# Decoder layer with paged latent attention, depthwise convolution and routed experts

A Trainium2 kernel in raw Bass, and a series of changes to it. Each change is traced through the code, then its result is given.

Each engine runs its own instruction queue inside one block, and semaphores raised by transfers and instructions order them. The sync queue loads `X`, the weights and, through `load_pages`, the cache pages of eight decode sequences, which alternate between `ck[0]` and `ck[1]`. For each sequence the tensor engine transposes eight pages and forms keys and scores in PSUM, the scalar engine copies, squares and exponentiates, and the vector engine sums squares, scales scores and adds convolution taps to `acc`. The Pool engine squares the rope columns into `sqr` and multiplies the decode windows of `glu` by the taps into `s_prod`. Prompt attention, the merge of both branches, routing and the expert loop follow.

## The inputs

The reference program's inputs, by name, type and shape:

~~~text
x_prompt: float32 [1, 256, 1024]
x_sample: float32 [8, 8, 1024]
cache_kv_latent: float32 [1, 81, 128, 256]
cache_k_rope: float32 [1, 81, 128, 32]
state_conv: float32 [1, 8, 30, 512]
page_table: int32 [8, 8]
norm_mix: float32 [1, 1024]
w_in: float32 [1, 1024, 1696]
norm_q_lat: float32 [1, 384]
w_uq: float32 [1, 384, 8, 96]
norm_kv_lat: float32 [1, 256]
w_ukv: float32 [1, 256, 8, 128]
norm_qk_q: float32 [1, 80]
norm_qk_k: float32 [1, 80]
conv_w: float32 [1, 31, 512]
conv_b: float32 [1, 512]
conv_ln_g: float32 [1, 512]
conv_ln_b: float32 [1, 512]
norm_out_conv: float32 [1, 512]
norm_out_attn: float32 [1, 512]
w_out: float32 [1, 1024, 1024]
norm_ffn: float32 [1, 1024]
w_router: float32 [1, 1024, 32]
b_router: float32 [1, 32]
w_gate_up: float32 [1, 32, 1024, 2048]
b_gate_up: float32 [1, 32, 2048]
w_down: float32 [1, 32, 1024, 1024]
b_down: float32 [1, 32, 1024]
~~~

## The kernel

This version passes the check below. Parts that the changes do not touch are left out, as marked.

~~~python
import concourse.bass as bass
from concourse import mybir
from concourse.alu_op_type import AluOpType as ALU
from contextlib import ExitStack
F32 = mybir.dt.float32
I32 = mybir.dt.int32
U32 = mybir.dt.uint32
ACT = mybir.ActivationFunctionType
X_AXIS = mybir.AxisListType.X
D = 1024
KD = D // 128
SEQ, DEC_B, DEC_T = 256, 8, 8
NS = DEC_B * DEC_T
T = SEQ + NS
CHUNKS = [(0, 128), (128, 128), (256, NS)]
ORDER = (2, 0, 1)
NC = len(CHUNKS)
DC = 512
CC = DC // 128
W = 31
H, DN, DR, DV = 8, 64, 32, 64
DQ = DN + DR
QL, KVL = 384, 256
D_IN = 2 * DC + QL + KVL + DR
PAGE, PAGES = 128, 8
POOL_PAGES = 81
NE, TOPK = 32, 4
DE = 1024
LIMIT, ALPHA = 7.0, 1.702
EPS = 1e-6
SCALE = DQ ** -0.5
BIG = 4096.0
SLOTS = 64
OVER = 20
OVER_W = 64
ITEMS = NE + OVER_W
MAX_ITER = (NE + OVER) // 2
ONE, LAT = DR, DR + 4
CROW = LAT + KVL
SEG = W + DEC_T
SEG0 = W - 1 + SEQ
GLU_W = SEG0 + DEC_B * SEG
C_ID, C_UP, C_ONE, C_CAUS, C_IOTA, C_PIDX, C_EPS, C_ONE0 = 0, 128, 256, 384, 768, 832, 833, 834
C_W = 834 + 64
def decoder_layer(nc, ins, consts, outs):
# ... lines 46 to 52 left out
    with ctx:
        arena_w = 16384 + 8192 + 3072 + 13568 + 8544
        sb = ctx.enter_context(nc.sbuf_tensor("arena", [128, arena_w], F32))
        def view(off, *dims, rows=128):
            n = 1
            for d in dims:
                n *= d
            v = sb[0:rows, off:off + n]
            if len(dims) == 2:
                v = v.rearrange("p (a b) -> p a b", a=dims[0])
            if len(dims) == 3:
                v = v.rearrange("p (a b c) -> p a b c", a=dims[0], b=dims[1])
            return v
        def own(name, shape, dt=F32):
            return ctx.enter_context(nc.sbuf_tensor(name, shape, dt))
        R_GU, R_DN = 0, 16384
        R_X = R_DN + 8192
        R_W = R_X + 3072
        R_M = R_W + 13568
        gu_ring = view(R_GU, KD, 2 * DE)
        dn_ring = view(R_DN, KD, D)
        X = view(R_X, NC, D)
        o = R_GU
        def take(n):
            nonlocal o
            o += n
            return o - n
# ... lines 80 to 90 left out
        R_U = take(2304)
# ... lines 92 to 146 left out
        R_C = take(CC * GLU_W)
# ... lines 148 to 155 left out
        GT = view(take(384), 384)
# ... lines 157 to 196 left out
        gate4 = own("gate4", [128, NC, TOPK])
        gsum = own("gsum", [128, NC])
        tab_f = own("tab_f", [1, 80])
        tab = own("tab", [1, 80], I32)
        st6 = own("st6", [128, 6])
        mv = own("mv", [128, NC, 2])
        PS = [ctx.enter_context(nc.psum_tensor(f"bank{i}", [128, 512], F32)) for i in range(8)]
        sems = {}
        def S(name):
            if name not in sems:
                sems[name] = ctx.enter_context(nc.semaphore(name))
            return sems[name]
        def bc(ap, shape, axis):
            return ap.unsqueeze(axis).broadcast_to(shape)
        def page_count(n, t):
            return (n - t) * (16 * PAGES) + 32 * PAGES
        def windows(c):
            v = glu[:, c, SEG0:GLU_W].rearrange("p (s u) -> p s u", u=SEG)[:, :, 0:DEC_T]
            return bass.AP(v.tensor, v.offset, [list(d) for d in v.ap] + [[1, W]])
        block = ctx.enter_context(nc.Block())
        @block.sync
        def _(sp):
            sp.dma_start(X[:, 0:2, :], x_prompt[0].rearrange("(c p) d -> p c d", p=128)).then_inc(S("x_in"), 16)
            sp.dma_start(X[0:NS, 2, :], x_sample.rearrange("b t d -> (b t) d")).then_inc(S("x_in"), 16)
            for cols, arrived in ((slice(2 * DC, D_IN), "win_in"), (slice(0, 2 * DC), "winc_in")):
                for kk in range(2):
                    sp.dma_start(win[:, 4 * kk:4 * kk + 4, cols],
                                 w_in[0, 512 * kk:512 * kk + 512, cols].rearrange("(k p) n -> p k n", p=128)).then_inc(S(arrived), 16)
            w4 = w_ukv[0].rearrange("(l p) h d -> l p h d", p=128)
            for l in range(2):
                sp.dma_start(wk[:, l, :].rearrange("p (h d) -> p h d", h=H), w4[l][:, :, 0:DN]).then_inc(S("wkv_in"), 16)
                sp.dma_start(wv[:, l, :].rearrange("p (h d) -> p h d", h=H), w4[l][:, :, DN:128]).then_inc(S("wkv_in"), 16)
            sp.dma_start(wuq, w_uq[0].rearrange("(k p) h d -> p k (h d)", p=128)).then_inc(S("wuq_in"), 16)
            def load_pages(n, t, first):
                if not first:
                    sp.wait_ge(S("ck_used"), n - 1)
                for j in range(PAGES):
                    page = sp.value_load(pt_sb[0:1, bass.ds(n * PAGES + j, 1)], min_val=0, max_val=POOL_PAGES - 1)
                    sp.dma_start(ck[t][:, j, LAT:CROW],
                                 cache_kv[0, bass.ds(page, 1)].rearrange("a p c -> p (a c)")).then_inc(S(f"ck_in{t}"), 16)
                    sp.dma_start(ck[t][:, j, 0:DR],
                                 cache_kr[0, bass.ds(page, 1)].rearrange("a p c -> p (a c)")).then_inc(S(f"ck_in{t}"), 16)
            sp.wait_ge(S("pt_in"), 16)
            sp.wait_ge(S("proj_done"), 3 + 2 * CC)
            load_pages(0, 0, True)
            load_pages(1, 1, True)
            sp.dma_start(wout, w_out[0].rearrange("(k p) n -> p k n", p=128)).then_inc(S("wout_in"), 16)
            def gu_slot(e, j):
                sp.dma_start(gu_ring[:, 2 * j:2 * j + 2, :],
                             w_gate_up[0, bass.ds(e, 1), 256 * j:256 * j + 256]
                             .rearrange("a (k p) n -> p k (a n)", p=128)).then_inc(S(f"gu_in{j}"), 16)
            def dn_slot(e, j):
                sp.dma_start(dn_ring[:, 4 * j:4 * j + 4, :],
                             w_down[0, bass.ds(e, 1), 512 * j:512 * j + 512]
                             .rearrange("a (k p) n -> p k (a n)", p=128)).then_inc(S(f"dn_in{j}"), 16)
            def bias_row(e, t):
                sp.dma_start(bias[t][0:1, :], b_gate_up[0, bass.ds(e, 1), :]).then_inc(S(f"bias_in{t}"), 16)
            with sp.Fori(1, 4) as i:
                load_pages(2 * i, 0, False)
                load_pages(2 * i + 1, 1, False)
            sp.wait_ge(S("ck_used"), DEC_B)
            sp.dma_start(lng, conv_ln_g[0:1].partition_broadcast(128)).then_inc(S("ln_in"), 16)
# ... lines 259 to 267 left out
            def item(n, e, t):
                if isinstance(n, int) and n < 2:
                    pass
                else:
                    sp.wait_ge(S(f"bias_used{t}"), (n - t) // 2 if isinstance(n, int) else n_half[0])
                bias_row(e, t)
                for j in range(4):
                    sp.wait_ge(S(f"gu_used{j}" if j < 3 else "gu_done"), n)
                    gu_slot(e, j)
                for j in range(2):
                    sp.wait_ge(S("dn_used0" if j == 0 else "dn_done"), n)
                    dn_slot(e, j)
            n_half = [None]
# ... lines 281 to 299 left out
        def _(pool):
            pool.dma_start(pt_sb[:], page_table.rearrange("(a b) p -> a (b p)", a=1)).then_inc(S("pt_in"), 16)
            for t in (ss, rs):
                pool.memset(t[:], 0.0)
            pool.memset(cw[:, W * CC:32 * CC], 0.0).then_inc(S("zeroed"), 1)
            for t in (m1, dg, pn, qrT):
                pool.memset(t[:], 0.0)
# ... lines 307 to 321 left out
            pool.dma_start(br[:], b_router[0:1].partition_broadcast(128)).then_inc(S("wr_in"), 16)
            pool.dma_start(conv_s[0, :, 0:W - 1 - DEC_T, :], state_conv[0, :, DEC_T:W - 1, :]).then_inc(S("out"), 16)
            pool.wait_ge(S("x_T"), 6)
            pool.memset(glu[:, :, 0:W - 1], 0.0)
            pool.memset(glu[:, :, SEG0:GLU_W].rearrange("p c (s u) -> p c s u", u=SEG)[:, :, :, SEG - 1:SEG], 0.0)
            pool.memset(acc, 0.0).then_inc(S("conv_zero"), 1)
            pool.wait_ge(S("proj_done"), 3 + 2 * CC)
            pool.memset(ck[0][:, :, ONE:LAT], 1.0)
            pool.memset(ck[1][:, :, ONE:LAT], 1.0).then_inc(S("ck_ones"), 1)
            pool.wait_ge(S("ckv_done"), 3)
            pool.dma_start(lat_p[0, 0].rearrange("(c p) d -> p c d", p=128), ckv[:, 0:2, LAT:CROW]).then_inc(S("out"), 16)
            pool.dma_start(rope_p[0, 0].rearrange("(c p) d -> p c d", p=128), ckv[:, 0:2, 0:DR]).then_inc(S("out"), 16)
            pool.dma_start(lat_s[0].rearrange("b t d -> (b t) d"), ckv[0:NS, 2, LAT:CROW]).then_inc(S("out"), 16)
            pool.dma_start(rope_s[0].rearrange("b t d -> (b t) d"), ckv[0:NS, 2, 0:DR]).then_inc(S("out"), 16)
            pool.wait_ge(S("snew"), 1)
            v = snew[0:NS].rearrange("p (s h q) -> p s h q", s=8, h=8)
            pool.affine_select(out=v, in_=v, compare_op=ALU.is_ge, fill=-1e30, base=0,
                               pattern=[[-8, 8], [0, 8], [0, 8]], channel_multiplier=1).then_inc(S("snew_m"), 1)
            pool.wait_ge(S("snew_m"), 1)
            pool.affine_select(out=v, in_=v, compare_op=ALU.is_ge, fill=-1e30, base=0,
                               pattern=[[8, 8], [0, 8], [1, 8]], channel_multiplier=-1).then_inc(S("snew_m"), 1)
            def rope_squares(n, t, first):
                pool.wait_ge(S(f"ck_in{t}"), page_count(n, t))
                if not first:
                    pool.wait_ge(S("rss_done"), n)
                pool.tensor_tensor(sqr[:], ck[t][:, :, 0:DR], ck[t][:, :, 0:DR], ALU.mult).then_inc(S("sqr"), 1)
            rope_squares(0, 0, True)
            pool.wait_ge(S("q_ss"), NC)
            pool.wait_ge(S("k_ss"), NC)
            pool.wait_ge(S("glu"), CC)
            for c in range(CC):
                if c:
                    pool.wait_ge(S("s_sum"), c)
                pool.tensor_tensor(s_prod.rearrange("p (s q) j -> p s q j", s=DEC_B), windows(c),
                                   cw[:, 0:W * CC].rearrange("p (j c) -> p c j", c=CC)[:, c, :].unsqueeze(1).unsqueeze(1)
                                   .broadcast_to([128, DEC_B, DEC_T, W]), ALU.mult).then_inc(S("s_prod"), 1)
            pool.wait_ge(S("rows_ev"), 1)
            for b in range(DEC_B):
                pool.dma_start(conv_s[0, b, W - 1 - DEC_T:W - 1, :], row_out[8 * b:8 * b + 8, :]).then_inc(S("out"), 16)
            pool.dma_start(conv_p[0, 0], row_out2[0:W - 1, :]).then_inc(S("out"), 16)
            with pool.Fori(0, 3) as i:
                rope_squares(2 * i + 1, 1, False)
                rope_squares(2 * i + 2, 0, False)
            rope_squares(7, 1, False)
            pool.wait_ge(S("merged"), 6)
            pool.memset(bdn, 0.0)
            pool.memset(lgT[:], 0.0)
            pool.memset(GT[:], 0.0)
            pool.drain()
            pool.memset(xn2[NS:128, 2, :], 0.0)
            pool.drain()
            pool.memset(ysb, 0.0).then_inc(S("y_ev"), 2)
            pool.memset(selT, 0.0).then_inc(S("selT"), 1)
            pool.memset(bias[0], 0.0)
            pool.memset(bias[1], 0.0).then_inc(S("moe_zero"), 1)
            pool.wait_ge(S("moe_zero"), 1)
            pool.dma_start(bdn[0:NE, :], b_down[0]).then_inc(S("bdn_in"), 16)
        @block.tensor
        def _(pe):
            def mm(out, lhsT, rhs, a, b):
                return pe.matmul(out, lhsT, rhs, start=a, stop=b)
            def tr(out, in_, n=128):
                return pe.transpose(out, in_, ident[0:n, 0:n])
            pe.wait_ge(S("cst_in"), 16)
            pe.wait_ge(S("rows_in"), 16 * 7)
            tr(PS[7][:, 0:124], rows1[:], 124)
            tr(PS[7][:, 128:159], rows2[:], 31).then_inc(S("gains_T"), 1)
            for g in range(6):
# ... lines 390 to 394 left out
                last.then_inc(S("x_T"), 1)
            pe.wait_ge(S("st_in"), 32)
            pe.wait_ge(S("gains"), 1)
            for c in range(CC):
                for i in range(2):
                    last = tr(PS[6 + c // 2][:, 256 * (c % 2) + 120 * i:256 * (c % 2) + 120 * i + 120],
                              st_rows[:, i, 128 * c:128 * c + 128], 120)
            last.then_inc(S("state_T"), 1)
            pe.wait_ge(S("win_in"), 32)
            pe.wait_ge(S("xT"), 6)
            for c in ORDER:
                r, n = CHUNKS[c]
                for k in range(KD):
                    mm(PS[2 * c][0:n, 0:QL], xT[:, k, r:r + n], win[:, k, 1024:1408], k == 0, k == KD - 1)
                for k in range(KD):
                    last = mm(PS[2 * c + 1][0:n, 0:288], xT[:, k, r:r + n], win[:, k, 1408:1696], k == 0, k == KD - 1)
                last.then_inc(S("proj_done"), 1)
            def conv_in(c):
                a, g = (PS[6], PS[7]) if c % 2 == 0 else (PS[0], PS[1])
                if c == 0:
                    pe.wait_ge(S("state_ev"), CC)
                    pe.wait_ge(S("winc_in"), 32)
                if c == 1:
                    pe.wait_ge(S("ckv_done"), 2)
                if c >= 2:
                    pe.wait_ge(S("glu"), c - 1)
                for k in range(KD):
                    last = mm(g[:, 0:T], win[:, k, DC + 128 * c:DC + 128 * c + 128], xT[:, k, :], k == 0, k == KD - 1)
                last.then_inc(S("proj_done"), 1)
                for k in range(KD):
                    last = mm(a[:, 0:T], win[:, k, 128 * c:128 * c + 128], xT[:, k, :], k == 0, k == KD - 1)
                last.then_inc(S("proj_done"), 1)
            def q_up(i):
                r, n = CHUNKS[ORDER[i]]
                if i == 0:
                    pe.wait_ge(S("wuq_in"), 16)
                    pe.wait_ge(S("qlT"), 3)
                else:
                    pe.wait_ge(S("q_rope"), i)
                for hb in range(2):
                    for j in range(3):
                        last = mm(PS[4 + hb][0:n, 0:384], qlT[:, j, r:r + n], wuq[:, j, 384 * hb:384 * hb + 384], j == 0, j == 2)
                last.then_inc(S("q_up"), 1)
            def kv_up(i):
                r, n = CHUNKS[ORDER[i]]
                if i:
                    pe.wait_ge(S("glu"), 2 + i)
                for b, w in (((2, wk),), ((6, wk), (7, wv)), ((0, wk), (1, wv)))[i]:
                    for l in range(2):
                        last = mm(PS[b][0:n, 0:512], ckvT[:, l, r:r + n], w[:, l, :], l == 0, l == 1)
                last.then_inc(S("kv_up"), 1)
# ... lines 446 to 488 left out
            for l in range(2):
                mm(PS[2][0:NS, :], ckvT[:, l, SEQ:T], qabs[:, l, :], l == 0, False)
            mm(PS[2][0:NS, :], krn[:], qrT[:], False, True).then_inc(S("s_new"), 1)
            kv_up(2)
            for i in range(4):
# ... lines 494 to 516 left out
            def part_max(n):
                pe.wait_ge(S("m_part"), n + 1)
                tr(PS[6][:, 0:128], m1[:]).then_inc(S("m_T"), 1)
            def part_spread(n):
                pe.wait_ge(S("m_diag"), n + 1)
                mm(PS[6][:, 128:256], ones, dg[:], True, True).then_inc(S("m_all"), 1)
            def part_out(n, t):
                pe.wait_ge(S("probs"), n + 1)
                for b in range(PAGES):
                    mm(PS[7][0:64, 0:260], s_all[t][:, b, :], ck[t][:, b, ONE:CROW], b == 0, False)
                mm(PS[7][0:64, 0:260], pn[:], ckv[:, 2, ONE:CROW], False, True).then_inc(S("ck_used"), 1)
            def part_outT(n):
                pe.wait_ge(S("oc_n"), n + 1)
                for l in range(2):
                    last = tr(PS[6][:, 256 + 128 * l:384 + 128 * l], ocn[:, 128 * l:128 * l + 128])
                last.then_inc(S("oc_T"), 1)
            def sequence(n, t, first):
                pair = n - t
                def transposes(b):
                    m = n * PAGES + b
                    if not (first and b < 2):
                        pe.wait_ge(S("cT"), m - 1)
                    tr(PS[b % 2][:, 0:128], ck[t][:, b, LAT:LAT + 128])
                    tr(PS[b % 2][:, 128:256], ck[t][:, b, LAT + 128:CROW])
                    tr(PS[b % 2][:, 256:384], ck[t][:, b, 0:128]).then_inc(S("c_T"), 1)
                pe.wait_ge(S(f"ck_in{t}"), page_count(n, t))
                if first:
                    pe.wait_ge(S("ck_ones"), 1)
                transposes(0)
                for b in range(PAGES):
                    m = n * PAGES + b
                    if b < PAGES - 1:
                        transposes(b + 1)
                    pe.wait_ge(S("cT"), m + 1)
                    if not (first and b < 2):
                        pe.wait_ge(S("sq"), m - 1)
                    for l in range(2):
                        last = mm(PS[2 + b % 2][:, :], cT[:, b % 2, 128 * l:128 * l + 128], wk[:, l, :], l == 0, l == 1)
                    last.then_inc(S("keys"), 1)
                    half = PS[4 + b // 4][:, 128 * (b % 4):128 * (b % 4) + 128]
                    if b % 4 == 0 and not first:
                        pe.wait_ge(S("s_half"), 2 * n + b // 4 - 1)
                    cols = bass.ds(pair * 64, 128)
                    for l in range(2):
                        mm(half, cT[:, b % 2, 128 * l:128 * l + 128], qabs[:, l, cols], l == 0, False)
                    mm(half, cT[:, b % 2, 256:384], qrT[:, cols], False, True).then_inc(S("scores"), 1)
                    if not first:
                        if b == 1:
                            part_max(n - 1)
                        if b == 2:
                            part_spread(n - 1)
                        if b == 4:
                            part_out(n - 1, 1 - t)
                        if b == 6:
                            part_outT(n - 1)
# ... lines 572 to 580 left out
            def p_scores(h):
                if h >= 2:
                    pe.wait_ge(S("p_s"), h - 1)
                mm(PS[h % 2][:, 0:128], qT[0:DQ, h, 0:128], kT[0:DQ, h, 0:128], True, True)
                mm(PS[h % 2][:, 128:384], qT[0:DQ, h, 128:256], kT[0:DQ, h, :], True, True).then_inc(S("p_sc"), 1)
            def p_trans(h):
                pe.wait_ge(S("p_exp"), h + 1)
                if h >= 2:
                    pe.wait_ge(S("p_T"), h - 1)
                for j in range(3):
                    last = tr(PS[2 + h % 2][:, 128 * j:128 * j + 128], pr[h % 2][:, j, :])
                last.then_inc(S("p_tr"), 1)
            def p_out(h):
                pe.wait_ge(S("p_T"), h + 1)
                if h >= 2:
                    pe.wait_ge(S("p_o"), h - 1)
                v = slice(DV * h, DV * h + 128)
                mm(PS[4 + h % 2][:, 0:128], pT[h % 2][:, 0, :], vt[:, 0, v], True, True)
                mm(PS[4 + h % 2][:, 128:256], pT[h % 2][:, 1, :], vt[:, 0, v], True, False)
                mm(PS[4 + h % 2][:, 128:256], pT[h % 2][:, 2, :], vt[:, 1, v], False, True).then_inc(S("p_out"), 1)
            pe.wait_ge(S("s_half"), 2 * DEC_B)
            pe.wait_ge(S("sq"), PAGES * DEC_B)
            for h in range(H + 2):
                if h < H:
# ... lines 605 to 616 left out
            def mix_T(src, ready, c, bank):
                n = CHUNKS[c][1]
                pe.wait_ge(S(ready), c + 1)
                for j in range(CC):
                    last = tr(bank[:, 128 * j:128 * j + n], src[0:n, c, 128 * j:128 * j + 128], n)
                last.then_inc(S("mix_T"), 1)
# ... lines 623 to 635 left out
            def merge(c, hf, ks):
                r, n = CHUNKS[c]
                for k in ks:
                    last = mm(PS[(4, 0, 2)[c] + hf][0:n, :], xT[:, k, r:r + n], wout[:, k, 512 * hf:512 * hf + 512],
                              k == 4, k == 3)
                return last
# ... lines 642 to 681 left out
            mm(PS[2][0:NE, 0:128], upper[0:NE, 0:NE], extra[:], True, True)
            mm(PS[4][0:1, 0:128], ones[0:NE, 0:1], extra[:], True, True).then_inc(S("route_mm"), 1)
            for c in range(NC):
                tr(PS[5][0:NE, 128 * c:128 * c + 128], posI[:, c, 0:NE])
# ... lines 686 to 689 left out
            for c in range(NC):
# ... lines 691 to 693 left out
                mm(PS[3][:, 64 * c:64 * c + 64], GT[0:NE, cs], P[:], True, True)
            mm(PS[4][0:1, 128:192], pidx[0:NE, :], P[:], True, True).then_inc(S("route_mm"), 1)
            pe.wait_ge(S("bdn_in"), 16)
            for c in range(NC):
# ... lines 698 to 702 left out
            def gather(v):
                pe.wait_ge(S("sel"), v)
                for k in range(KD):
                    for c in range(NC):
                        last = mm(PS[5 + k // 4][:, 128 * (k % 4):128 * (k % 4) + 128],
                                  xn2[:, c, 128 * k:128 * k + 128], sel[:, c, :], c == 0, c == NC - 1)
                last.then_inc(S("gathered"), 1)
# ... lines 710 to 782 left out
        def _(act):
# ... lines 784 to 792 left out
            act.dma_start(sin[:], c_sin).then_inc(S("rope_in"), 16)
            act.dma_start(gkv[:], norm_kv_lat[0:1].partition_broadcast(128)).then_inc(S("g_in"), 16)
            for g, src in ((gqk, norm_qk_q), (gkk, norm_qk_k)):
                act.dma_start(g[:, 0:80], src[0:1].partition_broadcast(128)).then_inc(S("g_in"), 16)
                act.dma_start(g[:, 80:96], src[0:1, 64:80].partition_broadcast(128)).then_inc(S("g_in"), 16)
            for i in range(2):
                act.dma_start(st_rows[:, i, :], state_conv[0, 4 * i:4 * i + 4].rearrange("b t c -> (b t) c")).then_inc(S("st_in"), 16)
            act.preload_act_table_set("natural_log_exp_and_others")
            def copy(out, in_):
                return act.activation(out, in_, ACT.Copy)
            def root(out, in_, scale, own_input=True):
                p, tmp = in_.shape[0], lnx
                k = 1
# ... lines 806 to 833 left out
            def gate_exp(c):
                act.wait_ge(S("proj_done"), 3 + 2 * c + 1)
                if c >= 2:
                    act.wait_ge(S("glu"), c - 1)
                act.activation(eg[:, c % 2, :], PS[7 if c % 2 == 0 else 1][:, 0:T], ACT.Exp, scale=-1.0).then_inc(S("eg"), 1)
            def q_copy(i):
                c = ORDER[i]
                n = CHUNKS[c][1]
                act.wait_ge(S("q_up"), i + 1)
                q = qt[c][0:n].rearrange("p (h d) -> p h d", h=H)
                for hb in range(2):
                    src = PS[4 + hb][0:n, 0:384].rearrange("p (h d) -> p h d", h=4)
                    copy(q[:, 4 * hb:4 * hb + 4, 0:DN], src[:, :, 0:DN]).then_inc(S("q_nope"), 1)
            def q_root(i):
                c = ORDER[i]
                n = CHUNKS[c][1]
                act.wait_ge(S("q_rope"), i + 1)
                act.activation(sqs[0:n, 0, :], qt[c][0:n], ACT.Square).then_inc(S("q_sq"), 1)
                act.wait_ge(S("q_ss"), i + 1)
                root(r8[0:n, 0, :], s8[0:n, 0, :], 1 / DQ).then_inc(S("q_r"), 1)
            def k_root(i):
                c = ORDER[i]
                n = CHUNKS[c][1]
                act.wait_ge(S("kv_up"), i + 1)
                act.activation(sqs[0:n, 1, 0:512], PS[(2, 6, 0)[i]][0:n, :], ACT.Square).then_inc(S("k_sq"), 1)
                if i:
                    copy(vt[:, c, 0:512], PS[(7, 1)[i - 1]][:, :]).then_inc(S("v_done"), 1)
                act.wait_ge(S("k_ss"), i + 1)
                root(r8[0:n, 1 if i else 2, :], s8[0:n, 1, :], 1 / DQ).then_inc(S("k_r"), 1)
            gate_exp(0)
            gate_exp(1)
# ... lines 865 to 883 left out
            def rk(n, half):
                act.wait_ge(S("ss_half"), 2 * n + half + 1)
                root(r8[:, 4 * half:4 * half + 4, :], s8[:, 4 * half:4 * half + 4, :], 1 / DQ, False).then_inc(S("rk"), 1)
            def probs(n, t):
                act.wait_ge(S("s_sub"), n + 1)
                act.activation(s_all[t], s_all[t], ACT.Exp, scale=SCALE)
                act.activation(pn[0:NS, :], pn[0:NS, :], ACT.Exp, scale=SCALE).then_inc(S("probs"), 1)
            def sequence(n, t, first):
                def take_T(b):
                    m = n * PAGES + b
                    act.wait_ge(S("c_T"), m + 1)
                    if not (first and b < 2):
                        act.wait_ge(S("scores"), m - 1)
                    copy(cT[:, b % 2, :], PS[b % 2][:, 0:384]).then_inc(S("cT"), 1)
                take_T(0)
                for b in range(PAGES):
                    m = n * PAGES + b
                    if b < PAGES - 1:
                        take_T(b + 1)
                    act.wait_ge(S("keys"), m + 1)
                    if not (first and b < 2):
                        act.wait_ge(S("kss"), m - 1)
                    act.activation(sqk[b % 2], PS[2 + b % 2][:, :], ACT.Square).then_inc(S("sq"), 1)
                    if b == 0 and not first:
                        rk(n - 1, 1)
                    if b == 3 and not first:
                        probs(n - 1, 1 - t)
                    if b == 4:
                        rk(n, 0)
# ... lines 913 to 929 left out
            def p_T(h):
                act.wait_ge(S("p_tr"), h + 1)
                if h >= 2:
                    act.wait_ge(S("p_out"), h - 1)
                copy(pT[h % 2], PS[2 + h % 2][:, 0:384].rearrange("p (a b) -> p a b", a=3)).then_inc(S("p_T"), 1)
# ... lines 935 to 944 left out
            for c, (r, n) in enumerate(CHUNKS):
                act.activation(scr[0:n, DC * c:DC * c + DC], attn_t[0:n, c, :], ACT.Square, accum_out=ss[0:n, c:c + 1])
            root(rs[:, 0:3], ss[:, 0:3], 1 / DC).then_inc(S("root"), 1)
            act.wait_ge(S("mv"), 1)
            root(rs[:, 3:6], mv[:, :, 1], 1.0).then_inc(S("root"), 1)
# ... lines 950 to 952 left out
            for c in range(NC):
                act.activation(scr[:, DC * c:DC * c + DC], conv_t[:, c, :], ACT.Square, accum_out=ss[:, 6 + c:7 + c])
            root(rs[:, 6:9], ss[:, 6:9], 1 / DC).then_inc(S("root"), 1)
            act.wait_ge(S("h_rows"), NC)
            act.wait_ge(S("conv_n"), 3)
# ... lines 958 to 965 left out
            def sigmoid(i, t):
                act.wait_ge(S("g_min"), 2 * i + t + 1)
                act.activation(sgb_, gsb_, ACT.Sigmoid, scale=ALPHA).then_inc(S("sig"), 1)
            def h_rows_T(i, t):
                act.wait_ge(S("h_tr"), 2 * i + t + 1)
                copy(hT, PS[4][:, :]).then_inc(S("h_ev"), 1)
            def y_rows(i, t):
                act.wait_ge(S("dn_done"), 2 * i + t + 1)
                if t == 0:
                    act.wait_ge(S("combined"), 6 * i + 6)
                copy(ysb[64 * t:64 * t + 64, 0, :], PS[2][64 * t:64 * t + 64, :])
                u = 64 * (1 - t)
                copy(ysb[u:u + 64, 1, :], PS[3][u:u + 64, :]).then_inc(S("y_ev"), 1)
# ... lines 979 to 991 left out
        def _(dve):
            def tt(out, a, b, op):
                return dve.tensor_tensor(out, a, b, op)
            def ts(out, a, s1, s2=None, op0=ALU.mult, op1=ALU.mult):
                return dve.tensor_scalar(out, a, s1, s2, op0, op1) if s2 is not None else dve.tensor_scalar(out, a, s1, None, op0)
            dve.wait_ge(S("gains_T"), 1)
            dve.wait_ge(S("zeroed"), 1)
            dve.tensor_copy(cw[:, 0:124], PS[7][:, 0:124])
            dve.tensor_copy(gc[:], PS[7][:, 128:159]).then_inc(S("gains"), 1)
            dve.wait_ge(S("g_in"), 80)
            tt(gqk[:], gqk[:], gkk[:], ALU.mult)
            dve.wait_ge(S("root"), 1)
# ... lines 1004 to 1014 left out
            def seg(c, a, b):
                return glu[:, c, SEG0:GLU_W].rearrange("p (s u) -> p s u", u=SEG)[:, :, a:b]
# ... lines 1017 to 1054 left out
            def gated(c):
# ... lines 1056 to 1064 left out
                dve.drain()
                dve.tensor_copy(seg(c, W - 1, SEG - 1), gpk[:, c, :].rearrange("p (s q) -> p s q", s=DEC_B)).then_inc(S("glu"), 1)
            def q_rotate(i):
                c = ORDER[i]
# ... lines 1069 to 1098 left out
            def k_sums(i):
# ... lines 1100 to 1107 left out
                dve.drain()
                ts(s8[0:n, 1, :], s8[0:n, 1, :], ss[0:n, 12:13], None, ALU.add).then_inc(S("k_ss"), 1)
            def k_norm(i):
                c = ORDER[i]
# ... lines 1112 to 1121 left out
            dve.tensor_copy(ckvT[:, :, 0:SEQ].rearrange("p l (c x) -> p c l x", c=2),
                            PS[2][:, :].rearrange("p (c l x) -> p c l x", c=2, l=2)).then_inc(S("latT"), 1)
            dve.tensor_copy(ckvT[:, :, SEQ:T], PS[3][:, 0:256].rearrange("p (l x) -> p l x", l=2)[:, :, 0:NS]).then_inc(S("latT"), 1)
            dve.tensor_copy(krn[:], PS[3][:, 256:256 + NS]).then_inc(S("latT"), 1)
            for i, c in enumerate(ORDER):
# ... lines 1127 to 1154 left out
            tt(snew[0:NS].rearrange("p (s h q) -> p s h q", s=8, h=8), PS[2][0:NS, :].rearrange("p (s h q) -> p s h q", s=8, h=8),
               r8[0:NS, 2, :].unsqueeze(1).unsqueeze(3).broadcast_to([NS, 8, 8, 8]), ALU.mult).then_inc(S("snew"), 1)
            k_norm(1)
            q_rotate(2)
# ... lines 1159 to 1166 left out
            def scale_half(n, t, half):
                dve.wait_ge(S("rk"), 2 * n + half + 1)
                dve.wait_ge(S("scores"), n * PAGES + 4 * half + 4)
                src = PS[4 + half][:, :].rearrange("p (b c) -> p b c", b=4)[:, :, 64 * t:64 * t + 64]
                tt(s_all[t][:, 4 * half:4 * half + 4, :].rearrange("p b (h q) -> p b h q", h=H),
                   src.rearrange("p b (h q) -> p b h q", h=H),
                   bc(r8[:, 4 * half:4 * half + 4, :], [128, 4, H, DEC_T], 3), ALU.mult).then_inc(S("s_half"), 1)
            def maxima(n, t):
                scale_half(n, t, 1)
                dve.drain()
                dve.tensor_reduce(m1[:, 0:64], s_all[t].rearrange("p b c -> p c b"), X_AXIS, ALU.max)
                dve.drain()
                tt(m1[0:NS, 0:64], m1[0:NS, 0:64], snew[0:NS, bass.ds(n * 64, 64)], ALU.max).then_inc(S("m_part"), 1)
            def diagonal(n):
                dve.wait_ge(S("m_T"), n + 1)
                dve.tensor_reduce(mx[0:64, 0:1], PS[6][0:64, 0:128], X_AXIS, ALU.max)
                dve.drain()
                ts(dg[0:64, 0:64], ident[0:64, 0:64], mx[0:64, 0:1]).then_inc(S("m_diag"), 1)
            def subtract(n, t):
                dve.wait_ge(S("m_all"), n + 1)
                tt(s_all[t], s_all[t], bc(PS[6][:, 128:192], [128, PAGES, 64], 1), ALU.subtract)
                tt(pn[0:NS, :], snew[0:NS, bass.ds(n * 64, 64)], PS[6][0:NS, 128:192], ALU.subtract).then_inc(S("s_sub"), 1)
            def normalise(n):
                dve.wait_ge(S("ck_used"), n + 1)
                dve.reciprocal(rden[0:64, 0:1], PS[7][0:64, 0:1])
                dve.drain()
                ts(ocn[0:64], PS[7][0:64, 4:260], rden[0:64, 0:1]).then_inc(S("oc_n"), 1)
            def keep(n):
                dve.wait_ge(S("oc_T"), n + 1)
                dst = ocT.rearrange("p l (h x) -> p l h x", h=H)[:, :, :, bass.ds(n * DEC_T, DEC_T)]
                dve.tensor_copy(dst, PS[6][:, 256:512].rearrange("p (l x) -> p l x", l=2)[:, :, 0:64].rearrange("p l (h q) -> p l h q", h=H)).then_inc(S("ocT"), 1)
            def taps(j, part):
                for c in (2 * part, 2 * part + 1):
                    w = cw[:, bass.ds(j * CC + c, 1)]
                    dve.scalar_tensor_tensor(acc[:, c, 0:SEQ], glu[:, c, bass.ds(j, SEQ)], w, acc[:, c, 0:SEQ], ALU.mult, ALU.add)
            def sequence(n, t, first):
                dve.wait_ge(S("sqr"), n + 1)
                dve.tensor_reduce(rss[:], sqr[:], X_AXIS, ALU.add).then_inc(S("rss_done"), 1)
                for b in range(PAGES):
                    m = n * PAGES + b
                    dve.wait_ge(S("sq"), m + 1)
                    dve.tensor_reduce(s8[:, b, :], sqk[b % 2].rearrange("p (h d) -> p h d", h=H), X_AXIS, ALU.add).then_inc(S("kss"), 1)
                    if b % 4 == 3:
                        half = b // 4
                        dve.drain()
                        h8 = s8[:, 4 * half:4 * half + 4, :]
                        tt(h8, h8, bc(rss[:, 4 * half:4 * half + 4], [128, 4, H], 2), ALU.add).then_inc(S("ss_half"), 1)
                    if b == 5:
                        scale_half(n, t, 0)
                    if not first:
                        if b == 0:
                            maxima(n - 1, 1 - t)
                        if b == 1:
                            diagonal(n - 1)
                        if b == 2:
                            subtract(n - 1, 1 - t)
                        if b == 5:
                            normalise(n - 1)
                        if b == 6:
                            keep(n - 1)
                    taps(4 * n + b // 2, b % 2)
                    if first and b >= 4:
                        dve.wait_ge(S("s_prod"), b - 3)
                        dve.tensor_reduce(acc[:, b - 4, SEQ:T], s_prod, X_AXIS, ALU.add).then_inc(S("s_sum"), 1)
                    dve.drain()
            dve.wait_ge(S("snew_m"), 2)
            sequence(0, 0, True)
            with dve.Fori(0, 3) as i:
                sequence(2 * i + 1, 1, False)
                sequence(2 * i + 2, 0, False)
            sequence(7, 1, False)
            tt(acc[:, :, SEQ:T], acc[:, :, SEQ:T], bc(g_cb[:], [128, CC, NS], 2), ALU.add).then_inc(S("conv_done"), 1)
            maxima(7, 1)
            diagonal(7)
            subtract(7, 1)
            normalise(7)
            keep(7)
            def p_scores(h):
                dve.wait_ge(S("p_sc"), h + 1)
                if h >= 2:
                    dve.wait_ge(S("p_tr"), h - 1)
                tt(pr[h % 2], PS[h % 2][:, 0:384].rearrange("p (a b) -> p a b", a=3),
                   causal3.rearrange("p (a b) -> p a b", a=3), ALU.add).then_inc(S("p_s"), 1)
                dve.drain()
                dve.tensor_reduce(pm[:, h % 2, 0:1], pr[h % 2][:, 0, :], X_AXIS, ALU.max)
                dve.tensor_reduce(pm[:, h % 2, 1:2], pr[h % 2][:, 1:3, :], mybir.AxisListType.XY, ALU.max)
                dve.drain()
                ts(pm[:, h % 2, :], pm[:, h % 2, :], -SCALE).then_inc(S("p_m"), 1)
            def p_rows(h):
                dve.wait_ge(S("p_out"), h + 1)
                dve.reciprocal(rsm[:, h % 2, :], psm[:, h % 2, :])
                dve.drain()
                o = PS[4 + h % 2]
                for c in range(2):
                    last = ts(attn_t[:, c, DV * h:DV * h + DV], o[:, 128 * c:128 * c + DV], rsm[:, h % 2, c:c + 1])
                dve.drain()
                dve.engine_nop().then_inc(S("p_o"), 1)
# ... lines 1264 to 1286 left out
            dve.drain()
            tt(conv_t, conv_t, bc(lnb, [128, NC, DC], 1), ALU.add).then_inc(S("ln"), 1)
            def mix(i):
                kind, c = i // 3, i % 3
                r, n = CHUNKS[c]
                dve.wait_ge(S("mix_T"), i + 1)
                k = 4 if kind == 0 else 0
                tt(xT[:, k:k + 4, r:r + n], PS[(0, 1, 2, 6, 7, 6)[i]][:, :].rearrange("p (a b) -> p a b", a=4)[:, :, 0:n],
                   bc((g_oa if kind == 0 else g_oc)[:], [128, 4, n], 2), ALU.mult).then_inc(S("mixT"), 1)
            for i in range(3):
                mix(i)
# ... lines 1298 to 1389 left out
            dve.drain()
            dve.tensor_reduce(tab_f[0:1, 0:1], tab_f[0:1, 66:80], X_AXIS, ALU.add).then_inc(S("routed"), 1)
            dve.drain()
            ts(tab_f[0:1, 0:1], tab_f[0:1, 0:1], float(NE // 2), None, ALU.add)
# ... lines 1394 to 1411 left out
            def select(i):
                for t in range(2):
                    pos = posI[:, :, bass.ds(2 * i + t, 1)].broadcast_to([128, NC, SLOTS])
                    last = tt(sel[:, :, 64 * t:64 * t + 64], bc(iota, [128, NC, SLOTS], 1), pos, ALU.is_equal)
                dve.drain()
                dve.engine_nop().then_inc(S("sel"), 1)
            def select_gates(i):
                for c in range(NC):
                    pos = [posI[:, c, bass.ds(2 * i + t, 1)] for t in range(2)]
                    gat = [gateI[:, c, bass.ds(2 * i + t, 1)] for t in range(2)]
                    for k in range(3):
                        dve.tensor_scalar(selg[:, c, 64 * k:64 * k + 64], iota, pos[k % 2], gat[k % 2], ALU.is_equal, ALU.mult)
                dve.drain()
                dve.engine_nop().then_inc(S("selg"), 1)
            def take_tokens(v):
                dve.wait_ge(S("gathered"), v)
                for j in range(2):
                    tt(xg[:, 4 * j:4 * j + 4, :], PS[5 + j][:, :].rearrange("p (a b) -> p a b", a=4),
                       bc(g_ffn[:, 4 * j:4 * j + 4], [128, 4, 128], 2), ALU.mult)
                dve.drain()
                dve.engine_nop().then_inc(S("xg"), 1)
            def swiglu(i, t):
                dve.wait_ge(S("gu_done"), 2 * i + t + 1)
                ts(gsb_, PS[0][:, :], LIMIT, None, ALU.min).then_inc(S("g_min"), 1)
                ts(usb_, PS[1][:, :], -LIMIT, LIMIT, ALU.max, ALU.min).then_inc(S("gu_ev"), 1)
                dve.drain()
                dve.scalar_tensor_tensor(usb_, usb_, 1.0, gsb_, ALU.add, ALU.mult)
                dve.drain()
                dve.wait_ge(S("sig"), 2 * i + t + 1)
                tt(hsb, usb_, sgb_, ALU.mult).then_inc(S("h"), 1)
            def add_rows(v):
                for q in range(6):
                    dve.wait_ge(S("combined"), 6 * v + q + 1)
                    xs = X[:, q // 2, 512 * (q % 2):512 * (q % 2) + 512]
                    tt(xs, xs, PS[5 + q % 3][:, :], ALU.add).then_inc(S("y_add"), 1)
# ... lines 1447 to 1463 left out
_INS = ["x_prompt", "x_sample", "cache_kv_latent", "cache_k_rope", "state_conv", "page_table", "norm_mix", "w_in",
# ... lines 1465 to 1467 left out
_OUTS = [(1, SEQ, D), (DEC_B, DEC_T, D), (1, 1, SEQ, KVL), (1, 1, SEQ, DR), (1, 1, W - 1, DC),
         (1, DEC_B, DEC_T, KVL), (1, DEC_B, DEC_T, DR), (1, DEC_B, W - 1, DC)]
def _constants():
# ... lines 1471 to 1486 left out
    pos[SEQ:T] = np.tile(PAGE * PAGES + np.arange(DEC_T), DEC_B)
# ... lines 1488 to 1491 left out
def kernel(**inputs):
# ... lines 1493 to 1498 left out
    for name in _INS:
        a = _np.ascontiguousarray(inputs[name])
        arrays[f"in_{name}_dram"] = a
        args.append(nc.dram_tensor(f"in_{name}_dram", a.shape, _mybir.dt.from_np(a.dtype), kind="ExternalInput").ap())
    consts = []
    for name, a in _constants().items():
        arrays[f"const_{name}_dram"] = a
        consts.append(nc.dram_tensor(f"const_{name}_dram", a.shape, _mybir.dt.float32, kind="ExternalInput").ap())
    outs = [nc.dram_tensor(f"out_{i}_dram", s, _mybir.dt.float32, kind="ExternalOutput").ap() for i, s in enumerate(_OUTS)]
# ... lines 1508 to 1511 left out
~~~

## The check

Each version is built for the chip and then run in the instruction-level simulator with its race detector on. The run must end, and the outputs must be finite and agree with the reference within bounds. A version can fail by a data race (a PSUM bank conflict among them), a semaphore race, a deadlock, NaN or inf, wrong values, a read of memory that it has not written, or a refusal by the build. The simulator fills memory that was never written with NaN and refuses most reads of bytes that still belong to an earlier tile.

## Change 1, to the kernel above

~~~diff
--- before.py
+++ after.py
@@ -209,9 +209,9 @@
         def bc(ap, shape, axis):
             return ap.unsqueeze(axis).broadcast_to(shape)
         def page_count(n, t):
-            return (n - t) * (16 * PAGES) + 32 * PAGES
+            return (n - t) * (8 * PAGES) + 16 * PAGES
         def windows(c):
-            v = glu[:, c, SEG0:GLU_W].rearrange("p (s u) -> p s u", u=SEG)[:, :, 0:DEC_T]
+            v = glu[:, bass.ds(c, 1), SEG0:GLU_W].rearrange("p c (s u) -> p (c s) u", u=SEG)[:, :, 0:DEC_T]
             return bass.AP(v.tensor, v.offset, [list(d) for d in v.ap] + [[1, W]])
         block = ctx.enter_context(nc.Block())
         @block.sync
@@ -228,14 +228,16 @@
                 sp.dma_start(wv[:, l, :].rearrange("p (h d) -> p h d", h=H), w4[l][:, :, DN:128]).then_inc(S("wkv_in"), 16)
             sp.dma_start(wuq, w_uq[0].rearrange("(k p) h d -> p k (h d)", p=128)).then_inc(S("wuq_in"), 16)
             def load_pages(n, t, first):
+                pages = [sp.value_load(pt_sb[0:1, bass.ds(n * PAGES + j, 1)], min_val=0, max_val=POOL_PAGES - 1)
+                         for j in range(PAGES)]
                 if not first:
                     sp.wait_ge(S("ck_used"), n - 1)
-                for j in range(PAGES):
-                    page = sp.value_load(pt_sb[0:1, bass.ds(n * PAGES + j, 1)], min_val=0, max_val=POOL_PAGES - 1)
+                for j, page in enumerate(pages):
+                    arrived = S(f"ck_in{t}" if j < PAGES // 2 else f"ck2_in{t}")
                     sp.dma_start(ck[t][:, j, LAT:CROW],
-                                 cache_kv[0, bass.ds(page, 1)].rearrange("a p c -> p (a c)")).then_inc(S(f"ck_in{t}"), 16)
+                                 cache_kv[0, bass.ds(page, 1)].rearrange("a p c -> p (a c)")).then_inc(arrived, 16)
                     sp.dma_start(ck[t][:, j, 0:DR],
-                                 cache_kr[0, bass.ds(page, 1)].rearrange("a p c -> p (a c)")).then_inc(S(f"ck_in{t}"), 16)
+                                 cache_kr[0, bass.ds(page, 1)].rearrange("a p c -> p (a c)")).then_inc(arrived, 16)
             sp.wait_ge(S("pt_in"), 16)
             sp.wait_ge(S("proj_done"), 3 + 2 * CC)
             load_pages(0, 0, True)
@@ -342,6 +344,7 @@
                                pattern=[[8, 8], [0, 8], [1, 8]], channel_multiplier=-1).then_inc(S("snew_m"), 1)
             def rope_squares(n, t, first):
                 pool.wait_ge(S(f"ck_in{t}"), page_count(n, t))
+                pool.wait_ge(S(f"ck2_in{t}"), page_count(n, t))
                 if not first:
                     pool.wait_ge(S("rss_done"), n)
                 pool.tensor_tensor(sqr[:], ck[t][:, :, 0:DR], ck[t][:, :, 0:DR], ALU.mult).then_inc(S("sqr"), 1)
@@ -349,18 +352,19 @@
             pool.wait_ge(S("q_ss"), NC)
             pool.wait_ge(S("k_ss"), NC)
             pool.wait_ge(S("glu"), CC)
-            for c in range(CC):
-                if c:
-                    pool.wait_ge(S("s_sum"), c)
+            def tap_products(c):
                 pool.tensor_tensor(s_prod.rearrange("p (s q) j -> p s q j", s=DEC_B), windows(c),
-                                   cw[:, 0:W * CC].rearrange("p (j c) -> p c j", c=CC)[:, c, :].unsqueeze(1).unsqueeze(1)
+                                   cw[:, 0:W * CC].rearrange("p (j c) -> p c j", c=CC)[:, bass.ds(c, 1), :].unsqueeze(1)
                                    .broadcast_to([128, DEC_B, DEC_T, W]), ALU.mult).then_inc(S("s_prod"), 1)
+            tap_products(0)
             pool.wait_ge(S("rows_ev"), 1)
             for b in range(DEC_B):
                 pool.dma_start(conv_s[0, b, W - 1 - DEC_T:W - 1, :], row_out[8 * b:8 * b + 8, :]).then_inc(S("out"), 16)
             pool.dma_start(conv_p[0, 0], row_out2[0:W - 1, :]).then_inc(S("out"), 16)
             with pool.Fori(0, 3) as i:
                 rope_squares(2 * i + 1, 1, False)
+                pool.wait_ge(S("s_sum"), i + 1)
+                tap_products(i + 1)
                 rope_squares(2 * i + 2, 0, False)
             rope_squares(7, 1, False)
             pool.wait_ge(S("merged"), 6)
@@ -534,6 +538,8 @@
                 pair = n - t
                 def transposes(b):
                     m = n * PAGES + b
+                    if b == PAGES // 2:
+                        pe.wait_ge(S(f"ck2_in{t}"), page_count(n, t))
                     if not (first and b < 2):
                         pe.wait_ge(S("cT"), m - 1)
                     tr(PS[b % 2][:, 0:128], ck[t][:, b, LAT:LAT + 128])
@@ -1199,15 +1205,16 @@
                 for c in (2 * part, 2 * part + 1):
                     w = cw[:, bass.ds(j * CC + c, 1)]
                     dve.scalar_tensor_tensor(acc[:, c, 0:SEQ], glu[:, c, bass.ds(j, SEQ)], w, acc[:, c, 0:SEQ], ALU.mult, ALU.add)
-            def sequence(n, t, first):
-                dve.wait_ge(S("sqr"), n + 1)
-                dve.tensor_reduce(rss[:], sqr[:], X_AXIS, ALU.add).then_inc(S("rss_done"), 1)
+            def sequence(n, t, first, chunk=None):
                 for b in range(PAGES):
                     m = n * PAGES + b
                     dve.wait_ge(S("sq"), m + 1)
                     dve.tensor_reduce(s8[:, b, :], sqk[b % 2].rearrange("p (h d) -> p h d", h=H), X_AXIS, ALU.add).then_inc(S("kss"), 1)
                     if b % 4 == 3:
                         half = b // 4
+                        if b == 3:
+                            dve.wait_ge(S("sqr"), n + 1)
+                            dve.tensor_reduce(rss[:], sqr[:], X_AXIS, ALU.add).then_inc(S("rss_done"), 1)
                         dve.drain()
                         h8 = s8[:, 4 * half:4 * half + 4, :]
                         tt(h8, h8, bc(rss[:, 4 * half:4 * half + 4], [128, 4, H], 2), ALU.add).then_inc(S("ss_half"), 1)
@@ -1225,14 +1232,15 @@
                         if b == 6:
                             keep(n - 1)
                     taps(4 * n + b // 2, b % 2)
-                    if first and b >= 4:
-                        dve.wait_ge(S("s_prod"), b - 3)
-                        dve.tensor_reduce(acc[:, b - 4, SEQ:T], s_prod, X_AXIS, ALU.add).then_inc(S("s_sum"), 1)
+                    if chunk is not None and b == 7:
+                        dve.wait_ge(S("s_prod"), chunk + 1)
+                        dve.tensor_reduce(acc[:, bass.ds(chunk, 1), SEQ:T].rearrange("p a b -> p (a b)"), s_prod,
+                                          X_AXIS, ALU.add).then_inc(S("s_sum"), 1)
                     dve.drain()
             dve.wait_ge(S("snew_m"), 2)
-            sequence(0, 0, True)
+            sequence(0, 0, True, 0)
             with dve.Fori(0, 3) as i:
-                sequence(2 * i + 1, 1, False)
+                sequence(2 * i + 1, 1, False, i + 1)
                 sequence(2 * i + 2, 0, False)
             sequence(7, 1, False)
             tt(acc[:, :, SEQ:T], acc[:, :, SEQ:T], bc(g_cb[:], [128, CC, NS], 2), ALU.add).then_inc(S("conv_done"), 1)
~~~

The change splits the page arrivals between `ck_in{t}` and `ck2_in{t}`, loads the page numbers earlier, spreads the tap products over the sequence loop and moves the `rss` reduction to the fourth page. Two things are to be checked: whether the `s_prod` and `s_sum` waits keep each chunk's product and sum in turn, and whether every read of `ck[t]` follows the semaphore of its pages.

Pool runs `tap_products(0)`, which takes `s_prod` to 1. Trip i of its loop then waits for `s_sum` at i + 1 before `tap_products(i + 1)` takes `s_prod` to i + 2. The vector engine reduces chunk 0 at `b == 7` of sequence 0 behind `s_prod` at 1, and chunk i + 1 at `b == 7` of sequence 2i + 1 behind i + 2. Each product is summed before the next overwrites it. Pool's wait in trip 0 needs sequence 0, and in trips 1 and 2 sequences 1 and 3, all earlier than the sequence that needs the new product, so no circle forms.

Four pages with two transfers of 16 add 128 per sequence to each of `ck_in{t}` and `ck2_in{t}`. `page_count` gives 128, then 256 for n - t = 2. `rope_squares` waits on both. The tensor engine waits on `ck_in{t}` before `transposes(0)` and on `ck2_in{t}` before page 4; `part_out` follows in the same queue. A refill waits for `ck_used`, which `part_out` raises after `probs`, a chain that passes through `ss_half`, the `rss` reduction and `sqr`. Every read follows its pages. The moved reduction still stands before the drain and the add that reads `rss`, and `rope_squares` overwrites `sqr` only after `rss_done` at n, which the earlier sequence raises at its fourth page.

Verdict: it passes the check.

Result: the version passed the check.

## Change 2, on top of change 1

~~~diff
--- before.py
+++ after.py
@@ -218,6 +218,8 @@
         def _(sp):
             sp.dma_start(X[:, 0:2, :], x_prompt[0].rearrange("(c p) d -> p c d", p=128)).then_inc(S("x_in"), 16)
             sp.dma_start(X[0:NS, 2, :], x_sample.rearrange("b t d -> (b t) d")).then_inc(S("x_in"), 16)
+            sp.wait_ge(S("g_in"), 80)
+            sp.wait_ge(S("st_in"), 32)
             for cols, arrived in ((slice(2 * DC, D_IN), "win_in"), (slice(0, 2 * DC), "winc_in")):
                 for kk in range(2):
                     sp.dma_start(win[:, 4 * kk:4 * kk + 4, cols],
@@ -538,8 +540,6 @@
                 pair = n - t
                 def transposes(b):
                     m = n * PAGES + b
-                    if b == PAGES // 2:
-                        pe.wait_ge(S(f"ck2_in{t}"), page_count(n, t))
                     if not (first and b < 2):
                         pe.wait_ge(S("cT"), m - 1)
                     tr(PS[b % 2][:, 0:128], ck[t][:, b, LAT:LAT + 128])
~~~

The change makes the sync queue wait on `g_in` and `st_in` before it loads `win`, and removes the tensor engine's wait on `ck2_in{t}` in `transposes`. Two things are to be checked: whether `g_in` and `st_in` reach 80 and 32 without needing a later sync-queue transfer, and whether `transposes` reads pages 4 to 7 of `ck[t]` only after they have landed.

On the scalar queue, one transfer into `gkv` and two each into `gqk` and `gkk` add 5 * 16 = 80 to `g_in`, and two transfers into `st_rows` add 32 to `st_in`. All read kernel inputs and are issued ahead of `act.preload_act_table_set`, on a queue of their own. The two new sync waits are met without a later sync transfer.

In the version it starts from, pages 4 to 7 add to `ck2_in{t}` and pages 0 to 3 to `ck_in{t}`. The tensor engine's remaining page wait, `pe.wait_ge(S(f"ck_in{t}"), page_count(n, t))`, asks for 128 in sequence 0, which is 4 * 2 * 16 for pages 0 to 3.

At `b` = 3 the engine calls `transposes(4)`. Its only wait is `cT` at 3, which the scalar engine raises by copying transposes of pages 0 to 2. The earlier waits on `sq` and `cT` likewise concern low pages, and Pool's wait on `ck2_in{t}` gates none of them. The first transpose then reads `ck[0][:, 4, LAT:LAT + 128]` while the transfer that writes it may still be in flight.

Verdict: it fails with a data race.

Result: the version failed with a data race.

~~~text
RaceCondition: Single-core race (core 0)
READ(arena) without proper synchronization with prior op WRITE(arena) that updates ck2_in0 to 16, but this READ only waited on ck2_in0 >= 0. The prior op is SDMA packets on HWDGE queue of SP (qSPDynamicHW) engines 0,1,2,3,4,5,6,7,8,9,10,11,12,13,14,15 (#19 on engine 0).
Prior Instruction I-183 :  SP DMACopy out=[dt.float32@arena_set+37044:[[49760, 128], [1, 256]], R64[SP_bcreg0_lo:SP_bcreg0_hi]] in=[dt.float32@in_cache_kv_latent_dram_set:R[SP_tmp_181][[256, 128], [1, 256]], R64[SP_bcreg0_lo:SP_bcreg0_hi]] queue=qSPDynamicHW mode=Copy oob_is_err=True cce_op=AluOpType.bypass single_packet=False ant_dge_precooked=True  update:S[ck2_in0]+=16
[cut]
~~~

## Change 3, on top of change 1

~~~diff
--- before.py
+++ after.py
@@ -344,7 +344,6 @@
                                pattern=[[8, 8], [0, 8], [1, 8]], channel_multiplier=-1).then_inc(S("snew_m"), 1)
             def rope_squares(n, t, first):
                 pool.wait_ge(S(f"ck_in{t}"), page_count(n, t))
-                pool.wait_ge(S(f"ck2_in{t}"), page_count(n, t))
                 if not first:
                     pool.wait_ge(S("rss_done"), n)
                 pool.tensor_tensor(sqr[:], ck[t][:, :, 0:DR], ck[t][:, :, 0:DR], ALU.mult).then_inc(S("sqr"), 1)
~~~

The change removes the wait on `ck2_in{t}` from `rope_squares`, which leaves the wait on `ck_in{t}` and, after the first sequence, the one on `rss_done`. Two things are to be checked: whether `load_pages` refills `ck[t]` only after `rope_squares` has read the earlier sequence, and whether all eight pages of `ck[t][:, :, 0:DR]` have landed when `rope_squares` reads them.

A refill of `ck[t]` waits for `ck_used`, which `part_out(n, t)` raises after `probs`. `probs` follows `s_sub`, and back from there come `m_all`, `m_diag`, `m_part` and both halves of scaled scores behind `rk`. `rk` needs `ss_half`, which the vector engine raises after `dve.wait_ge(S("sqr"), n + 1)` and the `rss` reduction. So `rope_squares` of the earlier sequence has finished reading before the refill starts.

For the reads, `rope_squares(0, 0, True)` keeps `pool.wait_ge(S(f"ck_in{t}"), page_count(n, t))`, that is 128. In the version it starts from, `load_pages` sends pages 0 to 3 to `ck_in0`, 4 * 2 * 16 = 128, and pages 4 to 7 to `ck2_in0`. The `tensor_tensor` reads `ck[t][:, :, 0:DR]`, all eight pages.

The tensor engine's wait on `ck2_in0` stands in its own queue and does not hold Pool. For later n, `rss_done` at n reports reductions of earlier sequences, not arrivals of this one. Pool's multiply can therefore read the rope columns of page 4 onward while their transfers are still writing them.

Verdict: it fails with a data race.

Result: the version failed with a data race.

~~~text
RaceCondition: Single-core race (core 0)
READ(arena) without proper synchronization with prior op WRITE(arena) that updates ck2_in0 to 32, but this READ only waited on ck2_in0 >= 0. The prior op is SDMA packets on HWDGE queue of SP (qSPDynamicHW) engines 0,1,2,3,4,5,6,7,8,9,10,11,12,13,14,15 (#20 on engine 0).
Prior Instruction I-186 :  SP DMACopy out=[dt.float32@arena_set+37008:[[49760, 128], [1, 32]], R64[SP_bcreg0_lo:SP_bcreg0_hi]] in=[dt.float32@in_cache_k_rope_dram_set:R[SP_tmp_184][[32, 128], [1, 32]], R64[SP_bcreg0_lo:SP_bcreg0_hi]] queue=qSPDynamicHW mode=Copy oob_is_err=True cce_op=AluOpType.bypass single_packet=False ant_dge_precooked=True  update:S[ck2_in0]+=16
[cut]
~~~

## Change 4, to the kernel above

~~~diff
--- before.py
+++ after.py
@@ -1199,9 +1199,7 @@
                 for c in (2 * part, 2 * part + 1):
                     w = cw[:, bass.ds(j * CC + c, 1)]
                     dve.scalar_tensor_tensor(acc[:, c, 0:SEQ], glu[:, c, bass.ds(j, SEQ)], w, acc[:, c, 0:SEQ], ALU.mult, ALU.add)
-            def sequence(n, t, first):
-                dve.wait_ge(S("sqr"), n + 1)
-                dve.tensor_reduce(rss[:], sqr[:], X_AXIS, ALU.add).then_inc(S("rss_done"), 1)
+            def sequence(n, t, first, chunk=None):
                 for b in range(PAGES):
                     m = n * PAGES + b
                     dve.wait_ge(S("sq"), m + 1)
~~~

The change removes the vector engine's wait on `sqr` and its reduction into `rss` from `sequence`, and adds a parameter `chunk` with default `None`. Two things are to be checked: whether `rss` holds the current sequence's sums when the add before `ss_half` reads it, and whether `rss_done` still reaches the counts that `rope_squares` waits for.

At `b % 4 == 3`, `sequence` computes `tt(h8, h8, bc(rss[:, 4 * half:4 * half + 4], [128, 4, H], 2), ALU.add)`. The values in `rss` came from `dve.tensor_reduce(rss[:], sqr[:], X_AXIS, ALU.add)`, which the diff deletes. Pool still fills `sqr`, but its sums no longer reach `rss`. In sequence 0, at `b` = 3, the vector engine needs `sq` at 4, which follows from `keys` and the pages of `ck[0]`. It gets there and reads an `rss` that holds no sums.

The deleted line also carried the increment of `rss_done`. `rope_squares(1, 1, False)` waits for `rss_done` at 1, a count that has lost its source, so Pool would stop there.

That second fault comes later. Before its loop, Pool's products for c = 1, 2 and 3 wait for `s_sum`, which the vector engine raises at `b` = 4, 5 and 6 of sequence 0. The add at `b` = 3 precedes all of these, so the read of unwritten `rss` is met first.

Verdict: it reads memory that it has not written, or goes out of bounds.

Result: the version read memory that it had not written, or went out of bounds.

~~~text
RuntimeError: Attempt to read data for sbuf tensor rss (id: 15) accessed memory that's uninitialized
~~~

## Change 5, to the kernel above

~~~diff
--- before.py
+++ after.py
@@ -218,6 +218,8 @@
         def _(sp):
             sp.dma_start(X[:, 0:2, :], x_prompt[0].rearrange("(c p) d -> p c d", p=128)).then_inc(S("x_in"), 16)
             sp.dma_start(X[0:NS, 2, :], x_sample.rearrange("b t d -> (b t) d")).then_inc(S("x_in"), 16)
+            sp.wait_ge(S("g_in"), 80)
+            sp.wait_ge(S("st_in"), 32)
             for cols, arrived in ((slice(2 * DC, D_IN), "win_in"), (slice(0, 2 * DC), "winc_in")):
                 for kk in range(2):
                     sp.dma_start(win[:, 4 * kk:4 * kk + 4, cols],
~~~

The change makes the sync queue wait for 80 on `g_in` and 32 on `st_in` between the loads of `X` and the loads of `win`. Two things are to be checked: whether `g_in` and `st_in` reach those counts without needing any transfer queued behind the new waits, and whether the readers of the delayed transfers, such as `win`, still wait on those transfers' own semaphores.

The scalar queue feeds both semaphores. One transfer into `gkv` and two each into `gqk` and `gkk` add 5 * 16 = 80 to `g_in`; two transfers into `st_rows` add 32 to `st_in`. They copy kernel inputs such as `norm_kv_lat` and `state_conv`, and stand ahead of `act.preload_act_table_set`. The scalar queue is an instruction stream of its own, and the Trainium skill, page "DMA: Bandwidth & Descriptors", states that DMA engines do not wait on semaphores. The counts are reached while the sync queue stands still.

The delayed transfers keep their own increments. The projections wait for `win_in` at 32, two transfers of 16; `conv_in` waits for `winc_in` at 32; `q_up` waits for `wuq_in` at 16. Page loads still follow `sp.wait_ge(S("proj_done"), 3 + 2 * CC)`, and their readers wait for `page_count`, 256 for the first sequence, which is all 16 transfers. Both loads of `X` are issued before the new waits. Starting the other loads later lengthens these waits and lets no reader pass its data.

Verdict: it passes the check.

Result: the version passed the check.
